# A change to a kernel

A Trainium2 kernel in Tile. Each change is traced through the code before it is run; then its result is given, and at the end why.

## The inputs

From the reference program:

~~~python
D_MODEL = 1024
BATCH = 1
SEQ = 512
DEPTH = 1
N_MEM = 256
D_MIX = D_MODEL
POOL_WIDTH = D_MIX // 2
POOL_WINDOWS = (2, 4, 8, 16)
POOL_GROUPS = len(POOL_WINDOWS)
POOL_GROUP_DIM = POOL_WIDTH // POOL_GROUPS
SGU_WIDTH = D_MIX - POOL_WIDTH
SGU_HEADS = 4
SGU_HEAD_DIM = SGU_WIDTH // SGU_HEADS
CHUNK = 128
D_IN_PROJ = POOL_WIDTH + 2 * SGU_WIDTH
XATTN_HEADS = 4
XATTN_HEAD_DIM = D_MODEL // XATTN_HEADS
D_FF = 2816
CONV_WIDTH = 3
EPS = 1e-6
ATTN_HEADS = 8
HEAD_DIM = 64
ATTN_WIDTH = ATTN_HEADS * HEAD_DIM
CONV_WIDTH_2 = D_MODEL - ATTN_WIDTH
CONV_KERNEL = 31
FFN_KERNEL = 3
BLOCK_Q = 128
IN_WIDTH = 3 * ATTN_WIDTH + 2 * CONV_WIDTH_2
_drawn_inputs = setup_inputs
def setup_inputs(seed=0):
    out = dict(first_inputs(seed))
    for name, value in second_inputs(seed + 1).items():
        if name != "x":
            out[name + "_2"] = value
    return out
def setup_inputs(seed=0):
    import zlib
    import numpy as np
    out = dict(_drawn_inputs(seed))
    spreads = {}
    factors = {'sgu_g': 3.735,
     'sgu_b': 2.856,
     'norm_xattn_g': 8.0,
     'mem_norm_g': 7.955,
     'conv_b': 4.377,
     'norm1_g_2': 5.606,
     'q_norm_g_2': 8.0,
     'k_norm_g_2': 8.0,
     'conv_dw_b_2': 8.0,
     'conv_ln_g_2': 24.484,
     'conv_ln_b_2': 47.431,
     'norm2_g_2': 5.4,
     'ffn_dw_b_2': 31.167,
     'norm_ffn_g': 3.893}
    for name, (base, spread) in spreads.items():
        noise = np.random.default_rng([zlib.crc32(name.encode()), seed]).standard_normal(out[name].shape)
        drawn = base * np.exp(spread * noise) if base else spread * noise
        out[name] = __import__('jax').numpy.asarray(drawn.astype(out[name].dtype))
    for name, factor in factors.items():
        out[name] = (out[name] * factor).astype(out[name].dtype)
    return out
~~~

## The kernel

This version passes the check below.

~~~python
from contextlib import ExitStack
import numpy as np
import concourse.bass as bass
import concourse.tile as tile
from concourse import mybir
from concourse._compat import with_exitstack
from concourse.masks import make_identity
F32 = mybir.dt.float32
F32R = mybir.dt.float32r
AF = mybir.ActivationFunctionType
ALU = mybir.AluOpType
AX = mybir.AxisListType
P = 128
T = 512
NT = T // P
D = 1024
KC = D // P
M = 256
NF = 22
PARTS = ((0, 8), (8, 8), (16, 6))
EPS = 1e-6
NTAP = 31
HD = 64
UNIT = 2048
def _plan():
    plan = []
    plan += [("w_in", "sta", (2 * u, 2 * u + 1)) for u in range(2)]
    plan += [("w_in", "mov", (1024, 4 * h)) for h in range(2)]
    plan += [("w_in", "sta", (4 + 2 * u, 5 + 2 * u)) for u in range(2)]
    plan += [("wk", "sta", (2 * u, 2 * u + 1)) for u in range(4)]
    plan += [("w_out", "sta", (2 * u, 2 * u + 1)) for u in range(4)]
    plan += [("wq", "sta", (2 * u, 2 * u + 1)) for u in range(4)]
    plan += [("wv", "mov", (512 * c, 4 * h)) for c in range(2) for h in range(2)]
    plan += [("wo", "sta", (2 * u, 2 * u + 1)) for u in range(4)]
    def ffn(up, down):
        ups = [[(up, "sta", (i, NF + i)) for i in range(f0, f0 + n)] for f0, n in PARTS]
        dns = [[(down, "dwn", (2 * u, f0, n)) for u in range(4)] for f0, n in PARTS]
        return ups[0] + ups[1] + dns[0] + ups[2] + dns[1] + dns[2]
    plan += ffn("w_up", "w_down")
    glu = [[("w_in_2", "sta", (12 + i, 16 + i))] for i in range(4)]
    qkv = [[("w_in_2", "mov", (512 * c, 4 * h)) for h in range(2)] for c in range(3)]
    plan += glu[0] + qkv[0] + glu[1] + qkv[1] + qkv[2] + glu[2] + glu[3]
    plan += [("w_out_2", "hlf", (n0, k0)) for k0 in (0, 4) for n0 in (0, 4)]
    plan += ffn("w_up_2", "w_down_2")
    return plan
PLAN = _plan()
_SMALL = {}
_n = 0
for _name, _cols in (
    ("g_mix", 8), ("g_x", 8), ("g_mem", 8), ("g_ffn", 8), ("g_fin", 8), ("g_1", 8), ("g_2", 8),
    ("pool_scale", 4), ("sgu_g", 4), ("conv_w", 3 * 44), ("conv_b", 44), ("qg", 1), ("kg", 1),
    ("dw_w", NTAP * 4), ("dw_b", 4), ("ln_g", 4), ("ln_b", 4), ("fdw_w", 3 * NF), ("fdw_b", NF),
    ("inv", 4 * 16),
):
    _SMALL[_name] = (_n, _cols)
    _n += _cols
NSMALL = _n
@with_exitstack
def block_kernel(
    ctx: ExitStack,
    tc: tile.TileContext,
    xT: bass.AP,
    memT: bass.AP,
    wts: bass.AP,
    small: bass.AP,
    sguw: bass.AP,
    sgub: bass.AP,
    poolw: bass.AP,
    outT: bass.AP,
    dbg=lambda *a: None,
):
    nc = tc.nc
    pe, act, dve, pool, sp = nc.tensor, nc.scalar, nc.vector, nc.gpsimd, nc.sync
    const = ctx.enter_context(tc.tile_pool(name="const", bufs=1))
    slots = ctx.enter_context(tc.tile_pool(name="slots", bufs=1))
    wp = ctx.enter_context(tc.tile_pool(name="wp", bufs=2))
    tp = ctx.enter_context(tc.tile_pool(name="tp", bufs=4))
    psp = ctx.enter_context(tc.tile_pool(name="psp", bufs=3, space=bass.MemoryType.PSUM))
    pss = ctx.enter_context(tc.tile_pool(name="pss", bufs=2, space=bass.MemoryType.PSUM))
    def pair():
        return psp.tile([P, 2, 512], F32, tag="pp", name="pp")
    def single():
        return pss.tile([P, 512], F32, tag="ps", name="ps")
    def t4():
        return tp.tile([P, 1056], F32, tag="t4", name="t4", bufs=3)
    def t2():
        return tp.tile([P, 512], F32, tag="t2", name="t2", bufs=2)
    def col(n):
        return tp.tile([P, n], F32, tag=f"col{n}", name=f"col{n}", bufs=8)
    def keep(name, n=4):
        return const.tile([P, n], F32, tag=name, name=name)
    def v3(tl, a, b):
        return tl[:, : a * b].rearrange("p (a b) -> p a b", a=a)
    def mm3(out, wh, wl, xh, xl, start, stop, **kw):
        pe.matmul(out, wh, xh, start=start, stop=False, **kw)
        pe.matmul(out, wh, xl, start=False, stop=False, **kw)
        pe.matmul(out, wl, xh, start=False, stop=stop, **kw)
    def identity(out, in_, scale=1.0, bias=0.0):
        act.activation(out, in_, AF.Identity, scale=scale, bias=bias)
    def copy_split(hi, lo, src):
        act.copy(hi, src)
        dve.tensor_tensor(lo, src, hi.bitcast(F32), ALU.subtract)
    def scale_split(hi, lo, src, g):
        act.activation(hi, src, AF.Identity, scale=g)
        dve.scalar_tensor_tensor(lo, src, g, hi.bitcast(F32), ALU.mult, ALU.subtract)
    def over2(ap, n=2):
        return ap.unsqueeze(1).to_broadcast([P, n, ap.shape[-1]])
    def slot(name, dt=F32R, cols=2048):
        return slots.tile([P, cols], dt, tag=name, name=name)
    def part(tl, a, b, at=0):
        return tl[:, at : at + a * b].rearrange("p (a b) -> p a b", a=a)
    class Chunks:
        def __init__(self, tiles, w=T):
            self.n = UNIT // w
            self.tiles = [part(tl, self.n, w) for tl in tiles]
        def __getitem__(self, ix):
            p, k, t = ix
            if isinstance(k, slice):
                i = k.start // self.n
                return self.tiles[i][p, k.start - i * self.n : k.stop - i * self.n, t]
            return self.tiles[k // self.n][p, k % self.n, t]
    def whole(name, dt=F32R):
        return Chunks([slot(name + "0", dt), slot(name + "1", dt)])
    def half(name, a, b, dt=F32R):
        return part(slot(name, dt), a, b)
    state = {"next": 0, "ready": []}
    def prep():
        i = state["next"]
        if i == len(PLAN):
            return
        state["next"] += 1
        _, kind, place = PLAN[i]
        n = place[2] * 256 if kind == "dwn" else UNIT
        raw = wp.tile([P, UNIT], F32, tag="raw", name="raw")
        hi = wp.tile([P, UNIT], F32R, tag="whi", name="whi")
        lo = wp.tile([P, UNIT], F32R, tag="wlo", name="wlo")
        sp.dma_start(out=raw[:, :n], in_=wts[i][:, :n])
        act.copy(hi[:, :n], raw[:, :n])
        dve.tensor_tensor(lo[:, :n], raw[:, :n], hi[:, :n].bitcast(F32), ALU.subtract)
        if kind == "hlf":
            views = tuple(w.rearrange("p (k j m) -> p k j m", k=4, j=4) for w in (hi, lo))
        elif kind == "mov":
            views = tuple(w.rearrange("p (k n) -> p k n", k=4) for w in (hi, lo))
        else:
            views = tuple(w[:, :n].rearrange("p (k j m) -> p k j m", j=2, m=P) for w in (hi, lo))
        state["ready"].append(views)
    def weights():
        while len(state["ready"]) < 2 and state["next"] < len(PLAN):
            prep()
        return state["ready"].pop(0)
    def sta_unit(xh, xl, nk=KC):
        wh, wl = weights()
        pt = pair()
        for k in range(nk):
            for j in range(2):
                mm3(pt[:, j, :], wh[:, k, j, :], wl[:, k, j, :], xh[:, k, :], xl[:, k, :],
                    k == 0, k == nk - 1)
        return pt
    def mov_stage(xh, xl, nt):
        pts = [pair() for _ in range((nt + 1) // 2)]
        for half in range(2):
            wh, wl = weights()
            for kk in range(4):
                k = 4 * half + kk
                for t in range(nt):
                    out = pts[t // 2][:, t % 2, :]
                    st = slice(t * P, (t + 1) * P)
                    mm3(out, xh[:, k, st], xl[:, k, st], wh[:, kk, :], wl[:, kk, :],
                        k == 0, k == KC - 1)
        return pts
    sm = const.tile([P, NSMALL], F32, tag="sm", name="sm")
    act.dma_start(out=sm, in_=small)
    def par(name, i=0, n=1):
        o = _SMALL[name][0] + i
        return sm[:, o : o + n]
    h = whole("A", F32)
    for c in range(4):
        act.dma_start(
            out=h[:, 2 * c : 2 * c + 2, :],
            in_=xT[2 * c * P : (2 * c + 2) * P, :].rearrange("(c p) t -> p c t", p=P),
        )
    memr = half("D0", KC, M, F32)
    act.dma_start(out=memr, in_=memT.rearrange("(c p) t -> p c t", p=P))
    gt = slot("G0", F32)
    sgw, plw, sgb = (part(gt, 4, P, 512 * i) for i in range(3))
    act.dma_start(out=sgw, in_=sguw.rearrange("s (h t) -> s h t", h=4))
    act.dma_start(out=plw, in_=poolw.rearrange("c (g d) -> c g d", g=4))
    act.dma_start(out=sgb, in_=sgub.rearrange("o (h t) -> o h t", h=4).to_broadcast([P, 4, P]))
    ident = const.tile([P, P], F32, tag="ident", name="ident")
    make_identity(nc, ident)
    ones = const.tile([P, P], F32, tag="ones", name="ones")
    dve.memset(ones, 1.0)
    mhalf = const.tile([P, 32], F32, tag="mhalf", name="mhalf")
    dve.memset(mhalf, -0.5)
    negone = const.tile([P, P], F32R, tag="negone", name="negone")
    dve.tensor_scalar(negone, ones, -1.0, None, ALU.mult)
    negtri = const.tile([P, P], F32R, tag="negtri", name="negtri")
    tri = t2()
    pool.memset(tri[:, :P], -1.0)
    pool.affine_select(out=tri[:, :P], in_=tri[:, :P], compare_op=ALU.is_ge, fill=0.0, base=0,
                       pattern=[[-1, P]], channel_multiplier=1)
    dve.tensor_copy(negtri, tri[:, :P])
    identr = const.tile([P, P], F32R, tag="identr", name="identr")
    dve.tensor_copy(identr, ident)
    never = const.tile([P, P], F32R, tag="never", name="never")
    nev = t2()
    pool.memset(nev[:, :P], -1.0e30)
    pool.affine_select(out=nev[:, :P], in_=nev[:, :P], compare_op=ALU.is_ge, fill=0.0, base=0,
                       pattern=[[-1, P]], channel_multiplier=1)
    dve.tensor_copy(never, nev[:, :P])
    class Stats:
        def __init__(self, w=T):
            self.w, self.n = w, 1024 // w
            self.tiles, self.acc = [], None
        def add(self, src, scale=None, last=False):
            sq = v3(t4(), self.n, self.w)
            if scale is None:
                act.activation(sq, src, AF.Square)
            else:
                for j in range(self.n):
                    act.activation(sq[:, j, :], src[:, j, :], AF.Square, scale=scale(j))
            sq = sq.rearrange("p a t -> p (a t)")
            if self.acc is None:
                acc = tp.tile([P, 512], F32, tag="acc", name="acc", bufs=2)
                self.acc = v3(acc, 512 // self.w, self.w)
                pool.tensor_tensor(acc, sq[:, :512], sq[:, 512:], ALU.add)
            else:
                acc = self.acc.rearrange("p a t -> p (a t)")
                pool.tensor_tensor(acc, acc, sq[:, :512], ALU.add)
                pool.tensor_tensor(acc, acc, sq[:, 512:], ALU.add)
            if last:
                self.tiles = [self.acc]
        def mean(self):
            return mean_col(self.tiles, self.w)
    def mean_col(tiles, w, n=D):
        nt = w // P
        ps = single()
        chunks = [tl[:, j, :] for tl in tiles for j in range(tl.shape[1])]
        for t in range(nt):
            for i, ch in enumerate(chunks):
                pe.matmul(ps[:, t : t + 1], ch[:, t * P : (t + 1) * P], ones[:, 0:1],
                          start=i == 0, stop=i == len(chunks) - 1)
        m = col(4)
        dve.tensor_scalar(m[:, :nt], ps[:, :nt], 1.0 / n, EPS, ALU.mult, ALU.add)
        return m
    def rsqrt(m, n, name=None):
        o = keep(name) if name else col(4)
        pool.tensor_tensor(o[:, :n], m[:, :n], mhalf[:, :n], ALU.pow)
        return o
    def spread(c, w=T):
        nt = w // P
        dg = t2()
        dg3 = v3(dg, nt, P)
        dve.tensor_tensor(dg3, over2(ident, nt), c[:, :nt].unsqueeze(2).to_broadcast([P, nt, P]),
                          ALU.mult)
        ps = single()
        pe.matmul(ps[:, :w], ones, dg[:, :w], start=True, stop=True)
        rb = tp.tile([P, 512], F32, tag="rb", name="rb", bufs=2)
        act.copy(rb[:, :w], ps[:, :w])
        return rb[:, :w]
    xh, xl = whole("B"), whole("C")
    st = Stats()
    for c in range(4):
        for j in (2 * c, 2 * c + 1):
            scale_split(xh[:, j, :], xl[:, j, :], h[:, j, :], par("g_mix", j))
        st.add(h[:, 2 * c : 2 * c + 2, :], last=c == 3)
        if c == 0:
            prep()
    dh, dl = half("E0", 4, T), half("E1", 4, T)
    for u in range(2):
        pt = sta_unit(xh, xl)
        if u == 0:
            rc = rsqrt(st.mean(), NT, "rc1")
            rb = spread(rc)
        pp = v3(t4(), 2, 528)
        pool.memset(pp[:, :, :16], 0.0)
        p = pp[:, :, 16:]
        dve.tensor_tensor(p, pt, over2(rb), ALU.mult)
        s = v3(t4(), 2, 528)
        dve.tensor_tensor(s[:, :, 1:], pp[:, :, 1:], pp[:, :, :527], ALU.add)
        sums = {}
        if u == 0:
            sums[0] = s[:, 0, 16:]
            s4 = v3(t4(), 2, 528)
            dve.tensor_tensor(s4[:, 1, 16:], s[:, 1, 16:], s[:, 1, 14:526], ALU.add)
            sums[1] = s4[:, 1, 16:]
        else:
            s4 = v3(t4(), 2, 528)
            dve.tensor_tensor(s4[:, :, 3:], s[:, :, 3:], s[:, :, 1:526], ALU.add)
            dve.tensor_tensor(s[:, :, 7:], s4[:, :, 7:], s4[:, :, 3:524], ALU.add)
            sums[0] = s[:, 0, 16:]
            dve.tensor_tensor(s4[:, 1, 16:], s[:, 1, 16:], s[:, 1, 8:520], ALU.add)
            sums[1] = s4[:, 1, 16:]
        for j in range(2):
            g = 2 * u + j
            hd = col(16)
            dve.tensor_tensor(hd, sums[j][:, 0:16], par("inv", 16 * g, 16), ALU.mult)
            dve.scalar_tensor_tensor(sums[j], sums[j], 0.5 ** (g + 1), p[:, j, :],
                                     ALU.mult, ALU.subtract)
            dve.tensor_tensor(sums[j][:, 0:16], hd, p[:, j, 0:16], ALU.subtract)
            copy_split(dh[:, g, :], dl[:, g, :], sums[j])
    vps = mov_stage(xh, xl, NT)
    vsb = half("F0", NT, 512, F32)
    usb = half("F1", 4, T, F32)
    gr = slot("G1")
    sgh, sgl, plh, pll = (part(gr, 4, P, 512 * i) for i in range(4))
    memst = Stats(M)
    mt = slot("H", F32R, 4224)
    mh, ml = part(mt, KC, M), part(mt, KC, M, 2048)
    pool.affine_select(out=sgw, in_=sgw, compare_op=ALU.is_ge, fill=0.0, base=0,
                       pattern=[[0, 4], [1, P]], channel_multiplier=-1)
    copy_split(sgh, sgl, sgw)
    copy_split(plh, pll, plw)
    for c in range(KC):
        scale_split(mh[:, c, :], ml[:, c, :], memr[:, c, :], par("g_mem", c))
    for c in range(2):
        memst.add(memr[:, 4 * c : 4 * c + 4, :], last=c == 1)
    vnh, vnl = half("D0", NT, 512), half("D1", NT, 512)
    bst = tp.tile([P, NT, 6], F32, tag="bst", name="bst", bufs=1)
    mv = tp.tile([P, NT, 2], F32, tag="mv", name="mv", bufs=1)
    for t in range(NT):
        act.activation(vsb[:, t, :], vps[t // 2][:, t % 2, :], AF.Gelu, scale=rc[:, t : t + 1])
        dve.bn_stats(bst[:, t, :], vsb[:, t, :])
        dve.bn_aggr(mv[:, t, :], bst[:, t, :])
    vr = col(4)
    dve.tensor_scalar(vr, mv[:, :, 1], EPS, None, ALU.add)
    vr = rsqrt(vr, NT)
    for t in range(NT):
        dve.tensor_scalar(vsb[:, t, :], vsb[:, t, :], mv[:, t, 0:1], vr[:, t : t + 1],
                          ALU.subtract, ALU.mult)
        copy_split(vnh[:, t, :], vnl[:, t, :], vsb[:, t, :])
    for u in range(2):
        pt = sta_unit(xh, xl)
        uu = usb[:, 2 * u : 2 * u + 2, :]
        dve.tensor_tensor(uu, pt, over2(rb), ALU.mult)
        act.activation(uu, uu, AF.Gelu)
    rcm = rsqrt(memst.mean(), 2, "rcm")
    rbm = spread(rcm, M)
    yh, yl = whole("B"), whole("C")
    for u in range(2):
        pt = pair()
        for j in range(2):
            g = 2 * u + j
            mm3(pt[:, j, :], plh[:, g, :], pll[:, g, :], dh[:, g, :], dl[:, g, :], True, True)
        for j in range(2):
            g = 2 * u + j
            scale_split(yh[:, g, :], yl[:, g, :], pt[:, j, :], par("pool_scale", g))
    kh, kl = half("E0", KC, M), half("E1", KC, M)
    for q2 in range(2):
        pt = pair()
        pv = pt.rearrange("p a (b m) -> p (a b) m", b=2)
        for u in range(2):
            wh, wl = weights()
            for j in range(2):
                for k in range(KC):
                    mm3(pv[:, 2 * u + j, :], wh[:, k, j, :], wl[:, k, j, :],
                        mh[:, k, :], ml[:, k, :], k == 0, k == KC - 1)
        kt = v3(t4(), 4, M)
        dve.tensor_tensor(kt, pv, over2(rbm, 4), ALU.mult)
        copy_split(kh[:, 4 * q2 : 4 * q2 + 4, :], kl[:, 4 * q2 : 4 * q2 + 4, :], kt)
    for u in range(2):
        pt = pair()
        for j in range(2):
            hh = 2 * u + j
            for n in range(NT):
                vs = slice(hh * P, (hh + 1) * P)
                mm3(pt[:, j, n * P : (n + 1) * P], vnh[:, n, vs], vnl[:, n, vs],
                    sgh[:, hh, :], sgl[:, hh, :], True, True)
        yt = v3(t4(), 2, 512)
        for j in range(2):
            hh = 2 * u + j
            dve.scalar_tensor_tensor(
                yt[:, j, :].rearrange("p (n t) -> p n t", n=NT),
                pt[:, j, :].rearrange("p (n t) -> p n t", n=NT),
                par("sgu_g", hh), over2(sgb[:, hh, :], NT), ALU.mult, ALU.add)
        dve.tensor_tensor(yt, yt, usb[:, 2 * u : 2 * u + 2, :], ALU.mult)
        copy_split(yh[:, 4 + 2 * u : 6 + 2 * u, :], yl[:, 4 + 2 * u : 6 + 2 * u, :], yt)
    def residual(xh, xl, nxt_h, nxt_l, g, nk=KC):
        st = Stats()
        for u in range(4):
            pt = sta_unit(xh, xl, nk)
            hu = h[:, 2 * u : 2 * u + 2, :]
            dve.tensor_tensor(hu, pt, hu, ALU.add)
            for c in (2 * u, 2 * u + 1):
                scale_split(nxt_h[:, c, :], nxt_l[:, c, :], h[:, c, :], par(g, c))
            st.add(hu, last=u == 3)
        return st
    x2h, x2l = whole("F"), whole("G")
    st = residual(yh, yl, x2h, x2l, "g_x")
    dbg("h1", h)
    qh, ql = whole("B"), whole("C")
    for u in range(4):
        pt = sta_unit(x2h, x2l)
        if u == 0:
            rc = rsqrt(st.mean(), NT)
            rs = keep("rs")
            dve.tensor_scalar(rs, rc, 1.0 / 16.0, None, ALU.mult)
            nrs = keep("nrs")
            dve.tensor_scalar(nrs, rc, -1.0 / 16.0, None, ALU.mult)
        copy_split(qh[:, 2 * u : 2 * u + 2, :], ql[:, 2 * u : 2 * u + 2, :], pt)
    vh, vl = half("D0", 2, D), half("D1", 2, D)
    pth, ptl = whole("F"), whole("G")
    prs = {}
    def scores(t):
        pt = pair()
        sv = pt.rearrange("p a (b m) -> p (a b) m", b=2)
        tt = slice(t * P, (t + 1) * P)
        for hh in range(4):
            for e in range(2):
                c = 2 * hh + e
                mm3(sv[:, hh, :], qh[:, c, tt], ql[:, c, tt], kh[:, c, :], kl[:, c, :],
                    e == 0, e == 1)
        mx = col(4)
        dve.tensor_reduce(mx, sv, AX.X, ALU.max)
        dve.tensor_scalar(mx, mx, nrs[:, t : t + 1], None, ALU.mult)
        pr = v3(t4(), 4, M)
        sums = col(4)
        for hh in range(4):
            act.activation(pr[:, hh, :], sv[:, hh, :], AF.Exp, bias=mx[:, hh : hh + 1],
                           scale=rs[:, t : t + 1], accum_out=sums[:, hh : hh + 1])
        inv = col(4)
        dve.reciprocal(inv, sums)
        dve.tensor_tensor(pr, pr, inv.unsqueeze(2).to_broadcast([P, 4, M]), ALU.mult)
        prs[t] = pr
    vps = {}
    def values(i):
        c, hf = divmod(i, 2)
        if hf == 0:
            vps[c] = [single() for _ in range(2)]
        wh, wl = weights()
        for kk in range(4):
            k = 4 * hf + kk
            for m in range(2):
                ms = slice(m * P, (m + 1) * P)
                mm3(vps[c][m], mh[:, k, ms], ml[:, k, ms], wh[:, kk, :], wl[:, kk, :],
                    k == 0, k == KC - 1)
        if hf == 1:
            cs = slice(512 * c, 512 * c + 512)
            for m in range(2):
                scale_split(vh[:, m, cs], vl[:, m, cs], vps[c][m], rcm[:, m : m + 1])
    def turn_over(t):
        pr = prs.pop(t)
        tt = slice(t * P, (t + 1) * P)
        tr = pair().rearrange("p a (b t) -> p (a b) t", b=4)
        for hh in range(4):
            for m in range(2):
                pe.transpose(tr[:, 2 * hh + m, :], pr[:, hh, m * P : (m + 1) * P], ident)
        for i in (0, 4):
            copy_split(pth[:, i : i + 4, tt], ptl[:, i : i + 4, tt], tr[:, i : i + 4, :])
    scores(0)
    scores(1)
    scores(2)
    values(0)
    turn_over(0)
    scores(3)
    values(1)
    turn_over(1)
    turn_over(2)
    values(2)
    turn_over(3)
    values(3)
    oh, ol = whole("B"), whole("C")
    for hh in range(4):
        pt = pair()
        for e in range(2):
            for m in range(2):
                vs = slice((2 * hh + e) * P, (2 * hh + e + 1) * P)
                mm3(pt[:, e, :], vh[:, m, vs], vl[:, m, vs], pth[:, 2 * hh + m, :],
                    ptl[:, 2 * hh + m, :], m == 0, m == 1)
        copy_split(oh[:, 2 * hh : 2 * hh + 2, :], ol[:, 2 * hh : 2 * hh + 2, :], pt)
    x3h, x3l = whole("F"), whole("G")
    st = residual(oh, ol, x3h, x3l, "g_ffn")
    dbg("h2", h)
    def ffn(xh, xl, st, places, evacuate, finish):
        rb = None
        acts = {}
        def up(i):
            nonlocal rb
            f0, n = PARTS[i]
            ah, al = (whole(s) for s in places[i])
            acts[i] = ah, al
            for c in range(n):
                pt = sta_unit(xh, xl)
                if rb is None:
                    rb = spread(rsqrt(st.mean(), NT))
                prod = t2()
                evacuate(f0 + c, pt, rb, prod)
                copy_split(ah[:, c, :], al[:, c, :], prod)
        def down(i):
            n = PARTS[i][1]
            ah, al = acts[i]
            for u in range(4):
                pt = sta_unit(ah, al, n)
                hu = h[:, 2 * u : 2 * u + 2, :]
                dve.tensor_tensor(hu, pt, hu, ALU.add)
                if i == 2:
                    finish(u)
        up(0)
        up(1)
        down(0)
        up(2)
        down(1)
        down(2)
    turn = [0]
    ht = slot("H", F32, 4224)
    def work(n):
        turn[0] = (turn[0] + 1) % 4
        return part(ht, 2, n, 1028 * turn[0])
    def taps(dst, hs, w, b):
        identity(dst, hs[:, 2:514], scale=w(2), bias=b)
        for k in (1, 0):
            dve.scalar_tensor_tensor(dst, hs[:, k : k + 512], w(k), dst, ALU.mult, ALU.add)
    def evac1(i, pt, rb, prod):
        hs = work(514)
        pool.memset(hs[:, :, 0:2], 0.0)
        dve.tensor_tensor(hs[:, :, 2:], pt, over2(rb), ALU.mult)
        a = work(512)
        for j in range(2):
            c = i + NF * j
            taps(a[:, j, :], hs[:, j, :], lambda k: par("conv_w", 44 * k + c), par("conv_b", c))
        act.activation(a[:, 0, :], a[:, 0, :], AF.Silu)
        dve.tensor_tensor(prod, a[:, 0, :], a[:, 1, :], ALU.mult)
    fg = keep("fg", 8)
    dve.tensor_tensor(fg, par("g_fin", 0, 8), par("g_1", 0, 8), ALU.mult)
    ph, pl = (None, None)
    st3, st4 = Stats(), Stats()
    def finish1(u):
        nonlocal ph, pl
        if ph is None:
            ph, pl = whole("B"), whole("C")
        hu = h[:, 2 * u : 2 * u + 2, :]
        st3.add(hu, last=u == 3)
        st4.add(hu, scale=lambda j: par("g_fin", 2 * u + j), last=u == 3)
        for c in (2 * u, 2 * u + 1):
            scale_split(ph[:, c, :], pl[:, c, :], h[:, c, :], fg[:, c : c + 1])
    ffn(x3h, x3l, st, (("D", "E"), ("B", "C"), ("D", "E")), evac1, finish1)
    dbg("h3", h)
    cc = part(ht, 4, 544)
    cv = part(ht, 4, T, 2176)
    pool.memset(cc[:, :, 0:30], 0.0)
    tables = "natural_log_exp_and_others"
    def glu(i):
        pt = sta_unit(ph, pl)
        if i == 0:
            norms()
        ab = v3(t4(), 2, 512)
        dve.tensor_tensor(ab, pt, over2(rb2), ALU.mult)
        sig = act.activation(ab[:, 1, :], ab[:, 1, :], AF.Sigmoid)
        if i > 0:
            with tc.issue_after(sig.ins):
                act.preload_act_table_set(tables)
        dve.tensor_tensor(cc[:, i, 30:542], ab[:, 0, :], ab[:, 1, :], ALU.mult)
    rb2 = None
    def norms():
        nonlocal rb2
        m3, m4 = st3.mean(), st4.mean()
        r3 = rsqrt(m3, NT, "r3")
        t = col(4)
        dve.tensor_scalar(t, m4, EPS, None, ALU.subtract)
        dve.tensor_tensor(t, t, r3, ALU.mult)
        dve.tensor_tensor(t, t, r3, ALU.mult)
        dve.tensor_scalar(t, t, EPS, None, ALU.add)
        dve.tensor_tensor(rr, rsqrt(t, NT), r3, ALU.mult)
        dve.tensor_tensor(rr2, rr, rr, ALU.mult)
        dve.tensor_scalar(rr2, rr2, 1.0 / HD, None, ALU.mult)
        rb2 = spread(rr)
        rb3 = spread(r3)
        for u in range(4):
            hu = h[:, 2 * u : 2 * u + 2, :]
            pool.tensor_tensor(hu, hu, over2(rb3), ALU.mult)
    rr, rr2 = keep("rr"), keep("rr2")
    qT = [half("G0", 4, T), half("G1", 4, T)]
    kT = [half("F0", 4, T), half("F1", 4, T)]
    def heads(dst, gain, sc):
        gc = col(1)
        dve.tensor_scalar(gc, par(gain), sc, None, ALU.mult)
        pts = mov_stage(ph, pl, NT)
        for t in range(NT):
            src = pts[t // 2][:, t % 2, :]
            sq = t2()
            act.activation(sq, src, AF.Square)
            ms = col(8)
            dve.tensor_reduce(ms, v3(sq, 8, HD), AX.X, ALU.add)
            dve.tensor_scalar(ms, ms, rr2[:, t : t + 1], EPS, ALU.mult, ALU.add)
            rm = col(8)
            pool.tensor_tensor(rm, ms, mhalf[:, :8], ALU.pow)
            dve.tensor_scalar(rm, rm, rr[:, t : t + 1], None, ALU.mult)
            qn = t2()
            dve.tensor_tensor(v3(qn, 8, HD), src.rearrange("p (a b) -> p a b", a=8),
                              rm.unsqueeze(2).to_broadcast([P, 8, HD]), ALU.mult)
            tr = single()
            tr3 = tr.rearrange("p (a b) -> p a b", a=4)
            for hp in range(4):
                pe.transpose(tr3[:, hp, :], qn[:, hp * P : (hp + 1) * P], ident)
            ts = slice(t * P, (t + 1) * P)
            scale_split(dst[0][:, :, ts], dst[1][:, :, ts], tr3, gc)
    zs, os = {}, {}
    def sticks(hp, a):
        w = T - a * P
        zt = pair()
        z = zt[:, :, a * P :]
        for e in range(2):
            hs = slice(e * HD, (e + 1) * HD)
            mm3(z[:, e, :], kT[0][hs, hp, a * P : (a + 1) * P], kT[1][hs, hp, a * P : (a + 1) * P],
                qT[0][hs, hp, a * P :], qT[1][hs, hp, a * P :], True, False, skip_group_check=True)
            pe.matmul(z[:, e, :P], identr, never, start=False, stop=False, skip_group_check=True)
        ex = v3(t4(), 2, w)
        act.activation(ex, z, AF.Abs)
        act.activation(ex, ex, AF.Exp, scale=-1.0)
        act.activation(ex, ex, AF.Ln, bias=1.0)
        dve.scalar_tensor_tensor(ex, z, 0.0, ex, ALU.max, ALU.add)
        copy_split(*blk(hp, a), ex)
        zs[hp, a] = zt
    def breaks(hp, a):
        w = T - a * P
        zt = zs.pop((hp, a))
        z = zt[:, :, a * P :]
        for e in range(2):
            for b in range(3, a, -1):
                for s in blk(hp, b):
                    pe.matmul(zt[:, e, b * P :], negone, s[:, e, :], start=False, stop=False,
                              skip_group_check=True)
            for i, s in enumerate(blk(hp, a)):
                pe.matmul(z[:, e, :], negtri, s[:, e, :], start=False, stop=i == 1,
                          skip_group_check=True)
        wt = v3(t4(), 2, w)
        act.activation(wt, z, AF.Exp)
        wth, wtl = (part(tl, 2, w, 1024 * (a % 2)) for tl in (spd[1], spd[2]))
        copy_split(wth, wtl, wt)
        if a == 3:
            os[hp] = [single() for _ in range(2)]
        o = os[hp]
        for e in range(2):
            vs = slice(hp * P, (hp + 1) * P)
            out = o[e][:, a * P :]
            args = ((v2h, wth), (v2h, wtl), (v2l, wth))
            for i, (vv, ww) in enumerate(args):
                pe.matmul(out, vv[:, a, vs], ww[:, e, :], start=a == 3 and i == 0,
                          stop=a == 0 and i == 2, skip_group_check=True)
        if a == 0:
            for e in range(2):
                hs = slice(e * HD, (e + 1) * HD)
                copy_split(qT[0][hs, hp, :], qT[1][hs, hp, :], o[e][hs, :])
    def conv(i):
        identity(cv[:, i, :], cc[:, i, 30:542], scale=par("dw_w", 4 * 30 + i), bias=par("dw_b", i))
        for k in range(30):
            dve.scalar_tensor_tensor(cv[:, i, :], cc[:, i, k : k + 512], par("dw_w", 4 * k + i),
                                     cv[:, i, :], ALU.mult, ALU.add)
    glu(0)
    heads(qT, "qg", HD ** -0.5)
    glu(1)
    heads(kT, "kg", 1.0)
    v2h, v2l = half("E0", 4, T), half("E1", 4, T)
    pts = mov_stage(ph, pl, NT)
    for t in range(NT):
        scale_split(v2h[:, t, :], v2l[:, t, :], pts[t // 2][:, t % 2, :], rr[:, t : t + 1])
    glu(2)
    glu(3)
    spb = [slot("B0"), slot("B1"), slot("C0")]
    spd = [slot("C1"), slot("D0"), slot("D1")]
    def blk(hp, a):
        if a == 0:
            return tuple(part(spd[0], 2, 512, 1024 * i) for i in range(2))
        if a == 2:
            return tuple(part(spb[2], 2, 256, 1024 * (hp % 2) + 512 * i) for i in range(2))
        w = T - a * P
        return tuple(part(spb[hp % 2], 2, w, (0 if a == 1 else 1536) + 2 * w * i) for i in range(2))
    seq = [(hp, a) for hp in range(4) for a in (3, 2, 1, 0)]
    AHEAD = 2
    for i, x in enumerate(seq):
        if i == 0:
            for y in seq[:AHEAD]:
                sticks(*y)
        if i + AHEAD < len(seq):
            sticks(*seq[i + AHEAD])
        breaks(*x)
    for i in range(4):
        conv(i)
    ch, cl = half("D0", 4, T), half("D1", 4, T)
    mu = single()
    for i in range(4):
        pe.matmul(mu, ones, cv[:, i, :], start=i == 0, stop=i == 3)
    sqs = []
    for i in range(2):
        for j in (2 * i, 2 * i + 1):
            dve.scalar_tensor_tensor(cv[:, j, :], mu, -1.0 / 512.0, cv[:, j, :], ALU.mult, ALU.add)
        sq = v3(t4(), 2, 512)
        act.activation(sq, cv[:, 2 * i : 2 * i + 2, :], AF.Square)
        sqs.append(sq)
    def half_out(xh, xl, evacuate):
        for n0 in (0, 4):
            wh, wl = weights()
            pts = [pair(), pair()]
            for k in range(4):
                for j in range(4):
                    mm3(pts[j // 2][:, j % 2, :], wh[:, k, j, :], wl[:, k, j, :], xh[:, k, :], xl[:, k, :],
                        k == 0, k == 3)
            for u in range(2):
                evacuate(n0 // 2 + u, pts[u])
    def attended(u, pt):
        for j in range(2):
            c = 2 * u + j
            dve.scalar_tensor_tensor(h[:, c, :], h[:, c, :], par("g_fin", c), pt[:, j, :],
                                     ALU.mult, ALU.add)
    half_out(qT[0], qT[1], attended)
    rbc = spread(rsqrt(mean_col(sqs, T, 512), NT))
    for i in range(4):
        dve.tensor_tensor(cv[:, i, :], cv[:, i, :], rbc, ALU.mult)
        act.activation(cv[:, i, :], cv[:, i, :], AF.Silu, scale=par("ln_g", i), bias=par("ln_b", i))
        copy_split(ch[:, i, :], cl[:, i, :], cv[:, i, :])
    xh, xl = whole("B"), whole("C")
    st = Stats()
    def convolved(u, pt):
        hu = h[:, 2 * u : 2 * u + 2, :]
        dve.tensor_tensor(hu, pt, hu, ALU.add)
        for c in (2 * u, 2 * u + 1):
            scale_split(xh[:, c, :], xl[:, c, :], h[:, c, :], par("g_2", c))
        st.add(hu, last=u == 3)
    half_out(ch, cl, convolved)
    dbg("x3", h)
    def evac2(i, pt, rb, prod):
        hs = work(514)[:, 0, :]
        pool.memset(hs[:, 0:2], 0.0)
        dve.tensor_tensor(hs[:, 2:514], pt[:, 0, :], rb, ALU.mult)
        a = work(512)[:, 0, :]
        taps(a, hs, lambda k: par("fdw_w", NF * k + i), par("fdw_b", i))
        act.activation(a, a, AF.Silu)
        dve.tensor_tensor(prod, pt[:, 1, :], rb, ALU.mult)
        dve.tensor_tensor(prod, prod, a, ALU.mult)
    def finish2(u):
        sp.dma_start(
            out=outT[2 * u * P : (2 * u + 2) * P, :].rearrange("(c p) t -> p c t", p=P),
            in_=h[:, 2 * u : 2 * u + 2, :],
        )
    ffn(xh, xl, st, (("E", "F"), ("G", "D"), ("E", "F")), evac2, finish2)
def _pack(a):
    a = {k: np.asarray(v) for k, v in a.items()}
    f32 = np.float32
    wts = np.zeros((len(PLAN), P, UNIT), f32)
    for i, (name, kind, place) in enumerate(PLAN):
        w = a[name][0]
        if kind == "mov":
            c0, k0 = place
            u = w[k0 * P : (k0 + 4) * P, c0 : c0 + 512].reshape(4, P, 512).transpose(1, 0, 2)
        elif kind == "hlf":
            n0, k0 = place
            u = w[k0 * P : (k0 + 4) * P, n0 * P : (n0 + 4) * P].reshape(4, P, 512).transpose(1, 0, 2)
        elif kind == "sta":
            u = np.stack([w[:, n * P : (n + 1) * P].reshape(KC, P, P) for n in place], axis=2)
            u = u.transpose(1, 0, 2, 3)
        else:
            n0, f0, n = place
            u = w[f0 * P : (f0 + n) * P, n0 * P : (n0 + 2) * P].reshape(n, P, 2, P).transpose(1, 0, 2, 3)
        u = u.reshape(P, -1)
        wts[i, :, : u.shape[1]] = u
    small = np.zeros((P, NSMALL), f32)
    def put(name, v):
        o, n = _SMALL[name]
        small[:, o : o + n] = v
    def cols(v):
        return np.asarray(v).reshape(-1, P).T
    put("g_mix", cols(a["norm_mix_g"]))
    put("g_x", cols(a["norm_xattn_g"]))
    put("g_mem", cols(a["mem_norm_g"]))
    put("g_ffn", cols(a["norm_ffn_g"]))
    put("g_fin", cols(a["final_norm_g"]))
    put("g_1", cols(a["norm1_g_2"]))
    put("g_2", cols(a["norm2_g_2"]))
    put("pool_scale", cols(a["pool_scale"]))
    put("sgu_g", cols(a["sgu_g"]))
    put("conv_w", cols(a["conv_w"]))
    put("conv_b", cols(a["conv_b"]))
    put("qg", np.tile(a["q_norm_g_2"][0], 2)[:, None])
    put("kg", np.tile(a["k_norm_g_2"][0], 2)[:, None])
    put("dw_w", cols(a["conv_dw_w_2"]))
    put("dw_b", cols(a["conv_dw_b_2"]))
    put("ln_g", cols(a["conv_ln_g_2"]))
    put("ln_b", cols(a["conv_ln_b_2"]))
    put("fdw_w", cols(a["ffn_dw_w_2"]))
    put("fdw_b", cols(a["ffn_dw_b_2"]))
    counts = np.minimum(np.arange(16)[None] + 1, 2 ** (np.arange(4)[:, None] + 1))
    put("inv", (1.0 / counts).astype(f32).reshape(1, 64))
    return {
        "xT": np.ascontiguousarray(a["x"][0].T),
        "memT": np.ascontiguousarray(a["mem"][0].T),
        "wts": wts,
        "small": small,
        "sguw": np.ascontiguousarray(a["sgu_w"][0].transpose(2, 0, 1).reshape(P, 4 * P)),
        "sgub": np.ascontiguousarray(a["sgu_b"][0].reshape(1, 4 * P)),
        "poolw": np.ascontiguousarray(a["pool_w"][0].transpose(1, 0, 2).reshape(P, 4 * P)),
    }
def kernel(**inputs):
    import concourse.bacc as _bacc
    import concourse.tile as _tile
    from concourse.bass_utils import run_bass_kernel_spmd as _run
    nc = _bacc.Bacc("TRN2", target_bir_lowering=False, num_devices=1)
    arrays, args = {}, []
    for name, a in _pack(inputs).items():
        arrays[f"in_{name}"] = a
        args.append(nc.dram_tensor(f"in_{name}", a.shape, mybir.dt.from_np(a.dtype), kind="ExternalInput").ap())
    args.append(nc.dram_tensor("out_0", (D, T), F32, kind="ExternalOutput").ap())
    with _tile.TileContext(nc) as tc:
        block_kernel(tc, *args)
    res = _run(nc, [arrays], core_ids=[0])
    return np.ascontiguousarray(res.results[0]["out_0"].T).reshape(1, T, D)
~~~

## The check

Each version is built for the chip and then run in the instruction-level simulator with its race detector on. The run must end, and the outputs must be finite and agree with the reference within bounds. A version can fail by a data race, a semaphore race, a deadlock, NaN or inf, wrong values, a read of memory that it has not written, or a refusal by the build. The simulator fills memory that was never written with NaN and refuses most reads of bytes that still belong to an earlier tile. Tile gives a tile its slot at its first write; tiles of one tag take their slots in the order in which the code first writes them, while other ready work may be reordered; a deadlock over slots is found when the kernel is built.

## Change 1, to the kernel above

~~~diff
--- before.py
+++ after.py
@@ -654,8 +654,7 @@
     pts = mov_stage(ph, pl, NT)
     for t in range(NT):
         scale_split(v2h[:, t, :], v2l[:, t, :], pts[t // 2][:, t % 2, :], rr[:, t : t + 1])
-    glu(2)
-    glu(3)
+    FILL = {4: 2, 10: 3}
     spb = [slot("B0"), slot("B1"), slot("C0")]
     spd = [slot("C1"), slot("D0"), slot("D1")]
     def blk(hp, a):
@@ -673,6 +672,8 @@
                 sticks(*y)
         if i + AHEAD < len(seq):
             sticks(*seq[i + AHEAD])
+        if i in FILL:
+            glu(FILL[i])
         breaks(*x)
     for i in range(4):
         conv(i)
~~~

### Trace

1. The diff, in order.
 - Hunk 1 removes `glu(2)` and `glu(3)` from before the `spb`/`spd` allocations and adds `FILL = {4: 2, 10: 3}`. It touches weight units, `ph`/`pl` (tags B0, B1, C0, C1), one `pp` pair each, `t4`, and `cc[:, 2]`, `cc[:, 3]`.
 - Hunk 2 calls `glu(FILL[i])` inside the attention loop, after `sticks(*seq[i + AHEAD])` and before `breaks(*x)`, at i = 4 and i = 10.

2. Weight order. PLAN places glu[2], glu[3] after qkv[2] and before the four `hlf` units. `sticks` and `breaks` never call `weights()`, so the pops at i = 4 and i = 10 still deliver glu[2] then glu[3]. `half_out` follows the loop. This closes.

3. `cc` and `rb2`. `glu(i)` writes `cc[:, i, 30:542]`, and `conv(i)` reads it after the loop. Both new calls occur inside the 16-trip loop, so all four channels are written before `conv`. `rb2` comes from `norms()` in `glu(0)`; its `rb` tag has 2 bufs (`rb2`, then `rb3`), and no further `spread` runs until `rbc`, after the loop. This closes.

4. PSUM pairs. `psp` has bufs=3, with two banks per pair. At i = 4 `sticks` has been called for seq[0..6] and `breaks` for seq[0..3], so pairs 4, 5, 6 are live when `glu(2)` asks for one. Does that alone lock? The glu pair waits for `breaks(*seq[4])`, which stands later in the code, but its work needs nothing from `glu(2)`, and ready work may be reordered. On its own this count is tight but not a cycle. At i = 10, pairs 10, 11, 12 are live in the same way.

5. What `glu` reads. `pt = sta_unit(ph, pl)` runs k = 0..7 over `xh[:, k, :]`. With `n = UNIT // 512 = 4`, k 0..3 lie in the tile of B0 and k 4..7 in B1 for `ph`; C0 and C1 serve `pl`. So every glu call reads all four tiles.

6. Who takes those tags next? `spb = [slot("B0"), slot("B1"), slot("C0")]` and `spd = [slot("C1"), ...]` come from `slots`, which has bufs=1. A new tile gets the slot at its first write, and the old tile's release depends on all its accessors, including those traced later. In the passing code the last accessor of `ph`/`pl` was `glu(3)`, before the loop.

7. First trips by hand. At i = 0 `sticks(0, 3)` ends in `copy_split(*blk(0, 3), ex)`. `blk(0, 3)` has w = 128 and picks `spb[0]`, columns 1536 and 1792: the first write to the new B0 tile. It needs the old `ph` B0 tile released. Who still reads that tile? `glu(2)` at i = 4 and `glu(3)` at i = 10. `sticks(0, 2)` likewise writes `spb[2]` (C0), held by `pl`.

8. Could the scheduler hoist both glu calls ahead of that write? Each needs a `pp` pair, and tiles of one tag are first written in code order. The pair of `glu(2)` follows those of seq[0..6], so it is the eighth in the loop. Pairs for seq[0], seq[1], seq[2] fill the three slots. The fourth, seq[3], needs the seq[0] pair released, which takes `breaks(0, 3)`. That reads `blk(0, 3)` in `pe.matmul(z[:, e, :], negtri, s[:, e, :], ...)`, whose write is the one waiting on B0.

9. The cycle is therefore: write of the new B0 → release of old `ph` B0 → `glu(2)` matmuls → eighth pair → fourth pair → `breaks(0, 3)` → write of the new B0. `glu(3)` at i = 10 adds a second one through the fourteenth pair. No compute timing breaks it, since every edge is a slot or data dependency.

10. Could it instead appear as a read of another tile's bytes? That would need the new B0 tile placed while `ph` still has readers, and the release rule holds the slot back. The stall therefore comes before any such read.

11. Remaining places. D0 and D1 (`spd[1]`, `spd[2]`) last held FFN activations with no later readers. E, F and G are not read by glu except through nothing new. `preload_act_table_set` after a Sigmoid mid-loop touches no buffer. No operand changes shape or memory.

12. Weighing: the B0/C0 slot cycle holds on every schedule and is met at the first `sticks`, when slots are assigned during the build. The tight pair count of step 4 is secondary. The forecast is a deadlock over slots found at build time.

Verdict before the run: it deadlocks (chance of passing: 3 in 100).

### Result

The version deadlocked.

~~~text
DeadlockException: Deadlock detected!
Tile whi_5441 (needed by I-5444, InstTensorCopy from kernel.py::138) is waiting for a slot of tag 'whi' (without tag= or offset=, a tile's tag is its name) of pool 'wp' (bufs=2); all of that tag's slots are held by whi_4899, whi_5165.
Tile B0_4960 (needed by I-4980, InstTensorCopy from kernel.py::101) is waiting for a slot of tag 'B0' (without tag= or offset=, a tile's tag is its name) of pool 'slots' (bufs=1); all of that tag's slots are held by B0_4124.
Tile raw_5885 (needed by I-5888, InstDMACopy from kernel.py::137) is waiting for a slot of tag 'raw' (without tag= or offset=, a tile's tag is its name) of pool 'wp' (bufs=2); all of that tag's slots are held by raw_5440, raw_5825.
Tile pp_5030 (needed by I-5031, InstMatmult from kernel.py::95) is waiting for a slot of tag 'pp' (without tag= or offset=, a tile's tag is its name) of pool 'psp' (bufs=3); all of that tag's slots are held by pp_4966, pp_4982, pp_4998.
Tile C0_4962 (needed by I-4996, InstTensorCopy from kernel.py::101) is waiting for a slot of tag 'C0' (without tag= or offset=, a tile's tag is its name) of pool 'slots' (bufs=1); all of that tag's slots are held by C0_4126.
If the tiles on a line above must be live at the same time, raise bufs= for their tag or give some of them another tag.
  line 803, in kernel: with _tile.TileContext(nc) as tc:
~~~

## Trying a fix

Step 9 found it. B0_4960 and C0_4962 wait for B0_4124 and C0_4126, the `ph` and `pl` tiles that `glu(2)` and `glu(3)` still read; pp_5030 waits behind three pairs. The repair must keep attention's storage off those four tags.

~~~diff
--- before.py
+++ after.py
@@ -605,5 +605,5 @@
                 qT[0][hs, hp, a * P :], qT[1][hs, hp, a * P :], True, False, skip_group_check=True)
             pe.matmul(z[:, e, :P], identr, never, start=False, stop=False, skip_group_check=True)
-        ex = v3(t4(), 2, w)
+        ex = scratch(w)
         act.activation(ex, z, AF.Abs)
         act.activation(ex, ex, AF.Exp, scale=-1.0)
@@ -624,8 +624,10 @@
                 pe.matmul(z[:, e, :], negtri, s[:, e, :], start=False, stop=i == 1,
                           skip_group_check=True)
-        wt = v3(t4(), 2, w)
+        wt = scratch(w)
         act.activation(wt, z, AF.Exp)
-        wth, wtl = (part(tl, 2, w, 1024 * (a % 2)) for tl in (spd[1], spd[2]))
-        copy_split(wth, wtl, wt)
+        wth = [tp.tile([P, 512], F32R, tag="t2", name="wth", bufs=2) for _ in range(2)]
+        wtl = [tp.tile([P, 512], F32R, tag="acc", name="wtl", bufs=2) for _ in range(2)]
+        for e in range(2):
+            copy_split(wth[e][:, :w], wtl[e][:, :w], wt[:, e, :])
         if a == 3:
             os[hp] = [single() for _ in range(2)]
@@ -636,5 +638,5 @@
             args = ((v2h, wth), (v2h, wtl), (v2l, wth))
             for i, (vv, ww) in enumerate(args):
-                pe.matmul(out, vv[:, a, vs], ww[:, e, :], start=a == 3 and i == 0,
+                pe.matmul(out, vv[:, a, vs], ww[e][:, :w], start=a == 3 and i == 0,
                           stop=a == 0 and i == 2, skip_group_check=True)
         if a == 0:
@@ -656,13 +658,22 @@
         scale_split(v2h[:, t, :], v2l[:, t, :], pts[t // 2][:, t % 2, :], rr[:, t : t + 1])
     FILL = {4: 2, 10: 3}
-    spb = [slot("B0"), slot("B1"), slot("C0")]
-    spd = [slot("C1"), slot("D0"), slot("D1")]
+    spb = [slot("D0"), slot("D1")]
+    odd = tp.tile([P, 512], F32R, tag="rb", name="odd", bufs=2)
+    tops = {}
+    flip = [0]
+    def scratch(w):
+        flip[0] = 1 - flip[0]
+        return part(ht, 2, w, 2176 + 1024 * flip[0])
     def blk(hp, a):
         if a == 0:
-            return tuple(part(spd[0], 2, 512, 1024 * i) for i in range(2))
+            if hp not in tops:
+                tops[hp] = [tp.tile([P, 1056], F32R, tag="t4", name="top", bufs=3) for _ in range(2)]
+            return tuple(part(tl, 2, 512) for tl in tops[hp])
+        if a == 1:
+            return tuple(part(spb[0], 2, 384, 768 * i) for i in range(2))
         if a == 2:
-            return tuple(part(spb[2], 2, 256, 1024 * (hp % 2) + 512 * i) for i in range(2))
-        w = T - a * P
-        return tuple(part(spb[hp % 2], 2, w, (0 if a == 1 else 1536) + 2 * w * i) for i in range(2))
+            return tuple(part(spb[1], 2, 256, 1024 * (hp % 2) + 512 * i) for i in range(2))
+        tl, at = (odd, 0) if hp % 2 else (spb[0], 1536)
+        return tuple(part(tl, 2, 128, at + 256 * i) for i in range(2))
     seq = [(hp, a) for hp in range(4) for a in (3, 2, 1, 0)]
     AHEAD = 2
@@ -673,7 +684,7 @@
         if i + AHEAD < len(seq):
             sticks(*seq[i + AHEAD])
+        breaks(*x)
         if i in FILL:
             glu(FILL[i])
-        breaks(*x)
     for i in range(4):
         conv(i)
~~~

Nothing writes tags B0 to C1 before `glu(3)`. No tag grows. Blocks 3 and 2 keep two copies for the two `sticks` ahead; blocks 1 and 0 are rewritten only after `breaks(hp, 0)`. Two `t4` slots hold block 0, leaving one for `glu`, whose pair now follows a freed one. `scratch` borrows the columns of `cv` before `conv`. The main risks are a mistaken lifetime in `t2`, `acc` or `rb`, and typed reuse of those slots. Chance of passing: 85 in 100.

The patched version passed the check.

The run confirms that both `glu` calls can stay in the loop; no chip ran it. The patch cures the fault, but gives up the second copy of block 1, the second buffer of `wth` and `wtl`, and most of the overlap of `conv` with attention. The move after `breaks` was not tested alone.

"must keep" is too strong: calling `glu` before the reuse also breaks the cycle. "Nothing writes tags B0 to C1" is false: `finish1` writes `ph` and `pl`; no attention block does.

## Why change 1 failed

The slot rules decide it: a tile gets its slot at its first write, the first writes of one tag's tiles keep code order, and a bufs=1 slot is free only after the old tile's last use. Before the change `glu(3)` stood ahead of the first `sticks`, so the last reader of `ph` and `pl` came before the reuse. The patched version gives the attention blocks other storage, so that reader may come late.

On a chip. The build stops while the instructions are being ordered, so no program exists and nothing reaches a chip.

The trace in hindsight. The forecast was right, and steps 6 to 9 decided it.

Step 4 is false in "tight but not a cycle". `glu(2)` first writes `ab`, a `t4` tile, before `breaks(*seq[4])` writes `wt`, also `t4`. By the tag order `wt` waits for `ab`, `ab` for the glu pair, and that pair for seq[4]'s pair, which the `Exp` into `wt` must read. That is a second cycle, which no run showed by itself. The patched version lacks it twice over: `wt` is no longer a `t4` tile, and `glu` comes after `breaks(*x)`.

Step 9 is false in "fourteenth pair": seven pairs, `glu(2)`, and six more make fourteen, so `glu(3)` takes the fifteenth.

To carry over. When a call moves past a point where the slots of a tag are reused, find the last use of each old tile whose slot is needed, and check whether that use, through its data or through its own tiles in the code order of their tags, waits on work behind the reuse.
